# A change to a kernel

A Trainium2 kernel in Tile. Each change is traced through the code before it is run; then its result is given, and at the end why.

## The inputs

From the reference program:

~~~python
D_MODEL = 1024
BATCH = 1
SEQ = 256
DEPTH = 1
PLE_DIM = 256
EPS = 1e-6
SSD_HEADS = 16
SSD_HEAD_DIM = 64
SSD_INNER = SSD_HEADS * SSD_HEAD_DIM
SSD_GROUPS = 2
SSD_STATE = 64
SSD_CONV = 4
SSD_CHUNK = 128
SSD_CONV_CH = SSD_INNER + 2 * SSD_GROUPS * SSD_STATE
ATT_HEADS = 16
ATT_HEAD_DIM = 64
ATT_INNER = ATT_HEADS * ATT_HEAD_DIM
MOBA_BLOCK = 256
MOBA_TOPK = 3
MOBA_QCHUNK = 16
ROPE_THETA = 10000.0
IN_SPLITS = (SSD_INNER, SSD_CONV_CH, SSD_HEADS, ATT_INNER, ATT_INNER, ATT_INNER, D_MODEL, D_MODEL)
IN_WIDTH = 7440
N_GROUPS = 4
EXPERTS_PER_GROUP = 8
TOPK_IN_GROUP = 2
D_EXPERT = 256
kernel_name = "hybrid_ssd_moba_hiermoe_block"
~~~

The reference program's inputs, by name, type and shape:

~~~text
x: float32 [1, 256, 1024]
p: float32 [1, 1, 256, 256]
positions: int32 [1, 256]
attn_norm_w: float32 [1, 1024]
w_in: float32 [1, 1024, 7440]
conv_w: float32 [1, 4, 1280]
conv_b: float32 [1, 1280]
dt_bias: float32 [1, 16]
a_log: float32 [1, 16]
d_skip: float32 [1, 16]
ssd_norm_w: float32 [1, 1024]
w_ssd_out: float32 [1, 1024, 1024]
w_attn_out: float32 [1, 1024, 1024]
w_out: float32 [1, 1024, 1024]
moe_norm_w: float32 [1, 1024]
w_router_group: float32 [1, 1024, 4]
b_router_group: float32 [1, 4]
w_router_expert: float32 [1, 1024, 32]
b_router_expert: float32 [1, 32]
w_exp_gate: float32 [1, 4, 8, 1024, 256]
w_exp_up: float32 [1, 4, 8, 1024, 256]
w_exp_down: float32 [1, 4, 8, 256, 1024]
ple_norm_w: float32 [1, 1024]
w_ple: float32 [1, 256, 1024]
w_ple_gate: float32 [1, 1024, 1024]
final_norm_w: float32 [1024]
~~~

## The kernel

This version passes the check below. Parts that the changes do not touch are left out, as marked.

~~~python
from collections import deque
import numpy as np
import concourse.bass as bass
import concourse.tile as tile
from concourse import mybir
from concourse.bass import ds
F32 = mybir.dt.float32
F32R = mybir.dt.float32r
BF16 = mybir.dt.bfloat16
I32 = mybir.dt.int32
U32 = mybir.dt.uint32
AF = mybir.ActivationFunctionType
OP = mybir.AluOpType
AX = mybir.AxisListType
ET = mybir.EngineType
PSUM = bass.MemoryType.PSUM
DRAM = bass.MemoryType.DRAM
P = 128
D = 1024
S = 256
NT = S // P
NK = D // P
NE = 32
CAP = 32
PREFETCH = {100: 4, 108: 1, 130: 4, 140: 2, 150: 2, 158: 1, 168: 1, 170: 1, 171: 5}
SPLIT_AHEAD = 2
SPLIT_UNTIL = 32
LOAD_AHEAD = 4
LOAD_UNTIL = 26
NPRE = 25
FIRST = 1
SCORES_FIRST = 200
NT1 = ((6, 0), (7, 0))
OUT_ACT = 384
GU_ORDER = {(7, 1): ((0, 1, 2), (3,))}
EARLY_SPLITS = 5
SPLIT_FIRST = 260
PLE_AT = 72
EMBED_AT = 6
MAXOV = 16
EPS = 1e-6
NPAGE = 26
NQUART = 4
BIG = -1.0e30
MAGIC = 12582912.0
IN_CHUNKS = (
# ... lines 47 to 52 left out
def columns(widths):
    at, o = {}, 0
    for n, w in widths:
        at[n] = (o, w)
        o += w
    return at, o
CST, CSTW = columns((("slot1", 32), ("io32", 32), ("gid", 32), ("io16", 16), ("eid", 1), ("r32", 8)))
PAR, PARW = columns((("mnw", 8), ("pnw", 8), ("br", 36), ("even", 8)))
EARLY, EARLYW = columns((("triu", 128), ("zero", 128), ("cmask", 128), ("ones", 128), ("invf", 32),
                         ("cw", 40), ("cb", 10), ("snw", 8), ("dskip", 8), ("alog", 16), ("dtb", 16)))
CSAW = EARLY["cw"][0]
# ... lines 64 to 67 left out
    parts = []
    e = -2
    for _ in range(6):
# ... lines 71 to 76 left out
def split_row_blocks(w, cols):
    out = []
    for c0, cw in cols:
        for h in range(2):
            out.append(w[h * 512:(h + 1) * 512, c0:c0 + cw].reshape(4, P, cw).transpose(1, 0, 2).reshape(-1))
    return np.concatenate(out)
def rows_apart(w):
    e, r, c = w.shape
    return np.ascontiguousarray(w.reshape(e, r // P, P, c).transpose(0, 2, 1, 3)).reshape(e, r, c)
def feature_cols(v):
    return v.reshape(-1, P).T
def halves_apart(w):
    e, r, c = w.shape
    return np.ascontiguousarray(w.reshape(e, 2, P, 2, c // 2).transpose(0, 2, 3, 1, 4)).reshape(e, 2 * r, c // 2)
# ... lines 91 to 95 left out
    def put(n, v):
        m, d = (CST, c) if n in CST else (EARLY, ca)
        d[:, m[n][0]:m[n][0] + m[n][1]] = v
# ... lines 99 to 148 left out
def build(tc, nc, A, out):
    from contextlib import ExitStack
    with ExitStack() as ctx:
        ctx.enter_context(tc.manual_schedule(engines={ET.SP}))
        emit(ctx, tc, nc, A, out)
def emit(ctx, tc, nc, A, out):
    V, SC, PE, G, SP = nc.vector, nc.scalar, nc.tensor, nc.gpsimd, nc.sync
    kp = ctx.enter_context(tc.tile_pool(name="keep", bufs=1))
    sm = ctx.enter_context(tc.tile_pool(name="small", bufs=2))
    pgp = ctx.enter_context(tc.tile_pool(name="pages", bufs=NPAGE))
    qp = ctx.enter_context(tc.tile_pool(name="quarter", bufs=NQUART))
    psp = ctx.enter_context(tc.tile_pool(name="psum", bufs=1, space=PSUM))
    drp = ctx.enter_context(tc.tile_pool(name="dram", bufs=1, space=DRAM))
    def pg(shape, name, dt=F32):
        return pgp.tile([P] + shape, dt, tag="pg", name=name)
    def qt(shape, name, dt=F32):
        return qp.tile([P] + shape, dt, tag="qt", name=name)
    def acc(name, n=2):
        return [psp.tile([P, 512], F32, tag="acc", name=f"{name}_{i}", bufs=4) for i in range(n)]
    def ps1(shape, name, parts=P, dt=F32):
        return psp.tile([parts] + shape, dt, tag="s", name=name, bufs=2)
    def ps2(shape, name, parts=P, dt=F32):
        return psp.tile([parts] + shape, dt, tag="pt", name=name, bufs=1)
    def ps3(shape, name, parts=P):
        return psp.tile([parts] + shape, F32, tag="o", name=name, bufs=1)
    mm = lambda o, l, r, start, stop: PE.matmul(o, l, r, start=start, stop=stop, skip_group_check=True)
    def mmh(o, l, r, start, stop):
        with tc.high_priority(offset=FIRST):
            mm(o, l, r, start, stop)
    def late(f):
        return lambda *a, **k: tc.keep_in_program_order(f(*a, **k))
    cst = kp.tile([P, CSTW], F32, name="cst")
    par = kp.tile([P, PARW], F32, name="par")
    C = lambda n: cst[:, CST[n][0]:CST[n][0] + CST[n][1]]
    R = lambda n: par[:, PAR[n][0]:PAR[n][0] + PAR[n][1]]
    x_sb = pg([NT, D], "x_sb")
    early = pg([2048], "early")
    E_ = lambda n: early[:, EARLY[n][0]:EARLY[n][0] + EARLY[n][1]]
    eo = [EARLYW]
    def et(shape, parts=P):
        n = int(np.prod(shape))
        a = early[0:parts, eo[0]:eo[0] + n]
        eo[0] += n
        assert eo[0] <= 2048
        if len(shape) == 1:
            return a
        names = "abcd"[:len(shape)]
        return a.rearrange(f"p ({' '.join(names)}) -> p {' '.join(names)}", **dict(zip(names, shape)))
    xn = pg([NT, D], "xn")
    ident = kp.tile([P, P], F32, name="ident")
# ... lines 199 to 203 left out
    def spread(row, ones, name):
        for c, o in enumerate(acc(name)):
            mm(o, ones, row[0:1, 512 * c:512 * c + 512], True, True)
            SC.copy(row[:, 512 * c:512 * c + 512], o)
# ... lines 208 to 221 left out
    def w_load(b):
        n, h, src, off, cw = blocks[b]
        t = pg([4, cw], f"wr{b}")
        raws[b] = t
        tf = t.rearrange("p k c -> p (k c)")
        for o, n in ((0, 2 * cw), (2 * cw, 2 * cw)) if b == 0 else ((0, 4 * cw),):
            SP.dma_start(tf[:, o:o + n], bass.AP(tensor=A[src].tensor, offset=A[src].offset + off + o,
                                                 ap=[[4 * cw, P], [1, n]]))
    def split(hi, lo, raw, pieces, scales=None):
        n = raw.shape[1]
        if scales is not None:
            for i in range(n):
                sc = scales[:, i:i + 1]
                SC.activation(hi[:, i], raw[:, i], AF.Copy, scale=sc)
                V.scalar_tensor_tensor(lo[:, i], raw[:, i], sc, hi[:, i].bitcast(F32), op0=OP.mult, op1=OP.subtract)
            return
        st = n // pieces
        for i in range(pieces):
            split_rows(hi, lo, raw, slice(i * st, (i + 1) * st))
    def split_rows(hi, lo, raw, s):
        SC.copy(hi[:, s], raw[:, s])
        V.tensor_tensor(lo[:, s], raw[:, s], hi[:, s].bitcast(F32), op=OP.subtract)
    def w_split(b):
        cw = blocks[b][4]
        his[b], los[b] = pg([4, cw], f"wh{b}", F32R), pg([4, cw], f"wl{b}", F32R)
        with tc.high_priority(offset=SPLIT_FIRST if b > 2 else 1):
            split(his[b], los[b], raws.pop(b), 2)
# ... lines 249 to 251 left out
    pos_i = kp.tile([P, NT], I32, name="pos_i")
    rank_c = kp.tile([P, 2 * P], BF16, name="rank_c")
# ... lines 254 to 256 left out
    mhalf = kp.tile([P, 4], F32, name="mhalf")
    G.memset(xn[0:1, 1, 0:P], 1.0)
    G.memset(mhalf, -0.5)
    def rms_inv(ss, n, scale, eps, name, E=V):
        v = sm.tile([P, n], F32, name="v" + name, tag="rv")
        r = sm.tile([P, n], F32, name="r" + name, tag="rr")
        E.tensor_scalar(v, ss, scale, eps, op0=OP.mult, op1=OP.add)
        G.tensor_tensor(r, v, mhalf[:, 0:n], op=OP.pow)
        return r
    hT_hi, hT_lo = pg([NK, S], "hT_hi", F32R), pg([NK, S], "hT_lo", F32R)
    inv1 = {}
    def norm_factor(t):
        if t == 0:
            ss = sm.tile([P, 2], F32, name="ss0")
# ... lines 271 to 273 left out
            tot = sm.tile([P, 1], F32, name="tot0")
            V.tensor_tensor(tot, ss[:, 0:1], ss[:, 1:2], op=OP.add)
        else:
# ... lines 277 to 279 left out
            tot = sm.tile([P, 1], F32, name="tot1")
            SC.activation(pg([D], "sq1"), x_sb[:, t, :], AF.Square, accum_out=tot)
        inv1[t] = rms_inv(tot, 1, 1.0 / D, EPS, f"a{t}")
    def norm_scale(t):
        for j in range(2):
            s = slice(512 * j, 512 * j + 512)
            if t:
                SC.activation(xn[:, t, s], xn[:, t, s], AF.Copy, scale=inv1[t])
            else:
                V.scalar_tensor_tensor(xn[:, t, s], x_sb[:, t, s], inv1[t], anb[:, s], op0=OP.mult, op1=OP.mult)
    def norm_transpose(t, j, between=lambda: None):
        ts_ = slice(t * P, (t + 1) * P)
        pt = ps1([4, P], f"hTp{t}{j}")
        for k4 in range(4):
            k = 4 * j + k4
            PE.transpose(pt[:, k4, :], xn[:, t, k * P:(k + 1) * P], ident)
        between()
        ks = slice(4 * j, 4 * j + 4)
        SC.copy(hT_hi[:, ks, ts_], pt)
        V.tensor_tensor(hT_lo[:, ks, ts_], pt, hT_hi[:, ks, ts_].bitcast(F32), op=OP.subtract)
    start = tc.manual_schedule(engines={ET.PE, ET.Activation, ET.DVE})
    start.__enter__()
    def row_splits(b):
        his[b], los[b] = (pg([4, blocks[b][4]], f"w{i}{b}", F32R) for i in "hl")
        rows = iter(range(4))
        def some_rows():
            i = next(rows)
            split_rows(his[b], los[b], raws[b], slice(i, i + 1))
            if i == 3:
                raws.pop(b)
        return some_rows
# ... lines 311 to 320 left out
    CW = lambda tap, f: cwh[:, tap * 10 + f:tap * 10 + f + 1]
    CB = lambda f: cwh[:, 40 + f:41 + f]
    trig = {}
    def emit_trig():
        W = NT * 32
        work = pg([2048], "trig")
# ... lines 327 to 331 left out
        posf = sm.tile([P, NT], F32, name="posf", tag="posf")
# ... lines 333 to 340 left out
        V.tensor_scalar(rd, pr, MAGIC, MAGIC, op0=OP.add, op1=OP.subtract)
        V.tensor_tensor(pr, pr, rd, op=OP.subtract)
# ... lines 343 to 345 left out
        V.tensor_scalar(r2, q, MAGIC, MAGIC, op0=OP.add, op1=OP.subtract)
        V.tensor_tensor(q, q, r2, op=OP.subtract)
# ... lines 348 to 355 left out
    T = {}
# ... lines 357 to 398 left out
    def ensure(b, ahead=None):
        if ahead is None:
            ahead = SPLIT_AHEAD if b < SPLIT_UNTIL else 1
        while splitted[0] <= min(b + ahead, len(blocks) - 1):
            while loaded[0] <= min(splitted[0] + (LOAD_AHEAD if b < LOAD_UNTIL else 1), len(blocks) - 1):
                w_load(loaded[0])
                loaded[0] += 1
            w_split(splitted[0])
            splitted[0] += 1
    def conv_silu(ps, raw, u, f0, nf, name):
        for i in range(nf // 2):
            SC.copy(raw[:, 2 * i:2 * i + 2], ps[i])
        for f in range(nf):
            SC.activation(u[:, f, :], ps[f // 2][:, f % 2, :], AF.Identity, scale=CW(3, f0 + f), bias=CB(f0 + f))
        for f in range(nf):
            for d in (1, 2, 3):
                V.scalar_tensor_tensor(u[:, f, d:S], raw[:, f, 0:S - d], CW(3 - d, f0 + f), u[:, f, d:S],
                                       op0=OP.mult, op1=OP.add)
        SC.activation(raw, u, AF.Tanh)
        V.scalar_tensor_tensor(u, raw, 1.0, u, op0=OP.add, op1=OP.mult)
    def ev_bc():
        ssd_s = pg([4, 512], "ssd_s")
        T["ssd_s"] = ssd_s
        raw = ssd_s[:, 0].rearrange("p (f s) -> p f s", f=2)
        T["bc"] = ssd_s[:, 1].rearrange("p (f s) -> p f s", f=2)
        conv_silu(T.pop("ps_bc"), raw, T["bc"], 8, 2, "bc")
    def ev_x(c):
        if c == 0:
            T["xraw"] = pg([NK, S], "xraw")
            T["xs"] = pg([NK, S], "xsT")
        s = slice(4 * c, 4 * c + 4)
        conv_silu(T.pop(f"ps_x{c}"), T["xraw"][:, s], T["xs"][:, s], 4 * c, 4, f"x{c}")
        if c == 1:
            T.pop("xraw")
# ... lines 433 to 450 left out
    def ev_z(c):
        ps = T.pop(f"ps_z{c}")
        if c == 0:
            T["gz"] = pg([NK, S], "gz")
        for i in range(2):
            g = T["gz"][:, 4 * c + 2 * i:4 * c + 2 * i + 2]
            SC.activation(g, ps[i], AF.Tanh, scale=0.5)
            V.scalar_tensor_tensor(g, g, 1.0, ps[i], op0=OP.add, op1=OP.mult)
    def ev_g(n, c):
        ps = T.pop(f"ps_{n}{c}")
        if c == 0:
            T["t" + n] = pg([NK, S], "t" + n)
        for i in range(2):
            SC.activation(T["t" + n][:, 4 * c + 2 * i:4 * c + 2 * i + 2], ps[i], AF.Tanh, scale=0.5)
# ... lines 465 to 470 left out
        SC.activation(u, ab, AF.Exp, scale=-1.0)
        V.tensor_scalar(d, u, 2.0, None, op0=OP.add)
        V.reciprocal(d, d)
        V.tensor_tensor(s, u, d, op=OP.mult)
        V.tensor_tensor(z, s, s, op=OP.mult)
# ... lines 476 to 478 left out
        V.scalar_tensor_tensor(q, q, 2.0, s, op0=OP.add, op1=OP.mult)
# ... lines 480 to 486 left out
    def ssd():
# ... lines 488 to 505 left out
        scr = drp.tile([16, NT, P], F32, name="scr")
        SP.dma_start(scr, acT)
        LT = []
# ... lines 509 to 538 left out
        XC = pg([NT, D], "XC")
# ... lines 540 to 561 left out
        for _ in range(4):
# ... lines 563 to 583 left out
    def ssd_norm():
# ... lines 585 to 595 left out
        sc_ = sm.tile([P, 4], F32, name="ssqc", bufs=1)
        V.tensor_copy(sc_.rearrange("p (g t) -> p g t", g=2), pss[:, :, :, 0])
        inv = rms_inv(sc_, 4, 1.0 / 512, 4 * EPS, "ssd")
        for _ in range(3):
# ... lines 600 to 638 left out
    def attention():
# ... lines 640 to 642 left out
        def scores(f):
# ... lines 644 to 653 left out
            m, nm, su = (sm.tile([P, 4], F32, name=f"{n}{f}", tag=n, bufs=3) for n in ("m", "nm", "su"))
# ... lines 655 to 671 left out
        def trans(h):
            pt = ps2([3, P], f"eT{h}")
            for j in range(3):
                PE.transpose(pt[:, j, :], ex[h][:, j * P:(j + 1) * P], ident)
            (SC.copy if h % 2 else V.tensor_copy)(ex[h].rearrange("p (a b) -> p a b", a=3), pt)
        def pv(f):
# ... lines 678 to 686 left out
            del ex[2 * f], ex[2 * f + 1]
            SC.copy(OT_hi[:, f, :], o)
            V.tensor_tensor(OT_lo[:, f, :], o, OT_hi[:, f, :].bitcast(F32), op=OP.subtract)
        for f in range(9):
# ... lines 691 to 702 left out
    EW = {}
    PG_ORDER = [(0, 0), (0, 1), (1, 0), (1, 1)]
    pgraw, tail = [], {}
    nload = [0]
    def expert_load(e, w):
        if w[0] == "d":
            if w != "d1":
                EW["d", e] = pg([4, 512], f"wd{e}")
            r = slice(2 * int(w[1]), 2 * int(w[1]) + 2) if w[1:] else slice(0, 4)
            SP.dma_start(EW["d", e][:, r], A["w_d"][e].rearrange("(p r) d -> p r d", r=4)[:, r])
        else:
            t = pg([NK, 256], f"w{w}{e}")
            SP.dma_start(t, A["w_" + w][e].rearrange("(p k) f -> p k f", k=NK))
            EW[w, e] = t
    def ple_load():
        tail["wple"] = pg([2, D], "wple")
        SP.dma_start(tail["wple"], A["w_ple"].rearrange("(k p) d -> p k d", p=P))
    def rows_load():
        page = pg([D + 2 * NT * 256], "rows")
        tail["pin"] = page[:, 0:NT * 256].rearrange("p (t f) -> p t f", t=NT)
        SP.dma_start(tail["pin"], A["p"].rearrange("(t p) f -> p t f", p=P))
        tail["fnw"] = page[:, NT * 256:NT * 256 + D]
        SP.dma_start(tail["fnw"][0:1], A["fnw"])
        tail["pT"] = page[:, NT * 256 + D:].rearrange("p (k s) -> p k s", k=2)
        G.memset(tail["pT"][0:1, 0, 0:P], 1.0)
    def ple_gate_load(kh, c):
        raw = pg([4, 512], f"pgr{kh}{c}")
        SP.dma_start(raw.rearrange("p k c -> p (k c)"),
                     bass.AP(tensor=A["w_pg"].tensor, offset=A["w_pg"].offset + (2 * c + kh) * P * 2048,
                             ap=[[2048, P], [1, 2048]]))
        pgraw.append(raw)
    queue = deque((expert_load, 4 * q + j, w) for q in range(NE // 4) for w in "gud" for j in range(4))
    for _ in range(4):
        queue.pop()
    queue.extend((expert_load, NE - 4 + j, w) for w in ("d0", "d1") for j in range(4))
    queue.insert(PLE_AT, (ple_load,))
    queue.insert(PLE_AT, (rows_load,))
    queue.extend((ple_gate_load, kh, c) for kh, c in PG_ORDER[:2])
    def prefetch(n):
        for _ in range(min(n, len(queue))):
            f, *a = queue.popleft()
            f(*a)
            nload[0] += 1
    sides = deque()
    def step(n=1):
        for _ in range(n):
            while sides:
                try:
                    next(sides[0])
                    break
                except StopIteration:
                    sides.popleft()
    step_no = [0]
    PRE = PREFETCH
    def tick():
        step()
        step_no[0] += 1
        prefetch(PRE.get(step_no[0], 0))
    def run(gen):
        for _ in gen:
            tick()
    b = 0
    T["dtv"] = kp.tile([P, NT, 16], F32, name="dtv")
# ... lines 766 to 854 left out
    lg = kp.tile([P, NT, 40], F32, name="lg")
    G.memset(lg[:, :, 4:8], BIG)
    mk = kp.tile([P, NT, NE], BF16, name="mk")
    comb = kp.tile([P, NT, NE], F32, name="comb")
    rk1 = kp.tile([P, NT, NE], F32, name="rk1")
    fac = kp.tile([P, NT, 2], F32, name="fac")
    nov_i = kp.tile([1, 1], I32, name="nov")
    def tn(shape, name, dt=F32, bufs=2):
        return sm.tile([P] + shape, dt, name=name, tag=name.rstrip("01"), bufs=bufs)
    half = lambda c: slice(512 * c, 512 * c + 512)
    ssm = [kp.tile([P, 2 + t], F32, name=f"ssm{t}") for t in range(NT)]
    xmT, plg, invm, top = {}, {}, {}, {}
    def x_mid(t, a, n):
        s = slice(a, a + n)
        V.scalar_tensor_tensor(x_sb[:, t, s], psos[t, a][:, 0:n], 0.5, x_sb[:, t, s],
                               op0=OP.mult, op1=OP.add)
    def x_square(t, a, n, i):
        SC.activation(qt([n], f"sqm{t}{i}"), x_sb[:, t, a:a + n], AF.Square, accum_out=ssm[t][:, i:i + 1])
    def x_trans(t, k0, n):
        pt = ps1([n, P], f"xmT{t}{k0}")
        for i in range(n):
            PE.transpose(pt[:, i, :], x_sb[:, t, (k0 + i) * P:(k0 + i + 1) * P], ident)
        xT = qt([n, P], f"xmTs{t}{k0}")
        SC.copy(xT, pt)
        for i in range(n):
            xmT[t, k0 + i] = xT[:, i]
    def x_logits(t, ks):
        if ks[0] == 0:
            plg[t] = (ps2 if t else ps3)([64], f"plg{t}")
        for k in ks:
            mm(plg[t], xmT.pop((t, k)), wrw[:, k, :], k == 0, k == NK - 1)
    def x_inv(t):
        sst = tn([1], f"sst{t}")
        V.tensor_reduce(sst, ssm[t], axis=AX.X, op=OP.add)
        invm[t] = rms_inv(sst, 1, 1.0 / D, EPS, f"m{t}")
    def x_fac(t):
        V.tensor_scalar(fac[:, t, 0:1], invm[t], 0.5, None, op0=OP.mult)
        V.scalar_tensor_tensor(fac[:, t, 1:2], invm[t], 0.5, invm[t], op0=OP.mult, op1=OP.mult)
# ... lines 893 to 916 left out
    def rank(t):
        prk = (ps2 if t else ps3)([NE], f"prk{t}")
        if t:
            mm(prk, onesb, mk[:, 0, :], True, False)
        mm(prk, trisb, mk[:, t, :], t == 0, True)
        V.scalar_tensor_tensor(rk1[:, t, :], prk, 1.0, mk[:, t, :], op0=OP.add, op1=OP.mult)
# ... lines 923 to 936 left out
        V.scalar_tensor_tensor(gs, d2, 1.0, gs, op0=OP.add, op1=OP.mult)
        yield
        V.reciprocal(gs, gs)
        V.scalar_tensor_tensor(oh2, oh2, d2, oh1, op0=OP.mult, op1=OP.add)
        yield
        V.tensor_scalar(comb[:, t, :], oh2, gs, None, op0=OP.mult)
    def weave(*gens):
        gens = list(gens)
        while gens:
            for g in list(gens):
                try:
                    next(g)
                except StopIteration:
                    gens.remove(g)
# ... lines 951 to 961 left out
        for _ in range(4):
            yield
        V.tensor_reduce(total, pm, axis=AX.X, op=OP.add)
# ... lines 965 to 967 left out
    def select(sel, q, t):
        V.tensor_tensor(sel[:, t], rk1[:, t, 4 * q:4 * q + 4, None].to_broadcast([P, 4, CAP]),
                        C("slot1")[:, None, :].to_broadcast([P, 4, CAP]), op=OP.is_equal)
    def new_sel(q):
        return sm.tile([P, NT, 4, CAP], F32, name=f"sel{q}", tag="sel", bufs=2)
    def flat(sel, t):
        return sel[:, t].rearrange("p e c -> p (e c)")
    def gather_tiles(n, name):
        return [a[:, 0:4 * n].rearrange("p (k n) -> p k n", k=4) for a in acc("gat" + name)]
    def gather_mm(pgts, t, rhs):
        for k in range(NK):
            mm(pgts[k // 4][:, k % 4, :], x_sb[:, t, k * P:(k + 1) * P], rhs, t + k % 4 == 0, t == NT - 1)
    def gather_out(dst, pgts, ks, E):
        k, n = ks[0], len(ks)
        o = pgts[k // 4][:, k % 4:k % 4 + n]
        if E is V:
            V.tensor_tensor(dst(k, k + n), o, R("mnw")[:, k:k + n, None].to_broadcast(list(o.shape)), op=OP.mult)
        else:
            for i in range(n):
                SC.activation(dst(k + i, k + i + 1)[:, 0], o[:, i], AF.Copy, scale=R("mnw")[:, k + i:k + i + 1])
# ... lines 988 to 1007 left out
    first = choose(0)
    for _ in range(5):
# ... lines 1010 to 1037 left out
    for k in (0, 4):
        gather_out(lambda a, b: hT0[a // 4][:, a % 4:a % 4 + b - a], pgts, (k, k + 1), V)
        gather_out(lambda a, b: hT0[a // 4][:, a % 4:a % 4 + b - a], pgts, (k + 2, k + 3), SC)
    hTg[0] = (lambda k: hT0[k // 4][:, k % 4]), sel
    weave(combine(1))
    prefetch(NPRE - nload[0])
    middle.__exit__(None, None, None)
    for _ in count_rounds():
        pass
    pgts = psos = wrw = None
    def gather(dst, rhs_of, n, name, E=V):
        pgts = gather_tiles(n, name)
        for t in range(NT):
            gather_mm(pgts, t, rhs_of(t))
        gather_out(dst, pgts, range(4), V)
        gather_out(dst, pgts, range(4, 8), E)
    def gather_quad(q):
        if q == 1 or q % 2 == 0:
            hTg["page"] = pg([NK, 256], f"hTg{q}")
        g, sel = hTg["page"][:, :, P * (q % 2):P * (q % 2) + P], new_sel(q)
        for t in range(NT):
            select(sel, q, t)
        gather(lambda a, b: g[:, a:b], lambda t: flat(sel, t), P, str(q), SC)
        hTg[q] = (lambda k: g[:, k]), sel
    def factors(sel, n, name):
        pf = ps3([2], "pf" + name, parts=n)
        for t in range(NT):
            mm(pf, sel(t), fac[:, t, :], t == 0, t == NT - 1)
        f = sm.tile([P, 2], F32, name="f" + name, tag="f", bufs=2)
        V.tensor_copy(f[0:n], pf)
        return f
    def hidden(pgu, f, n, name, filler=lambda: None):
        hq = qt([512], "hq" + name)
        hd = hq[:, 0:256]
        SC.activation(hd[0:n], pgu[:, 0:256], AF.Tanh, scale=f[0:n, 0:1])
        V.scalar_tensor_tensor(hd[0:n], hd[0:n], 1.0, pgu[:, 0:256], op0=OP.add, op1=OP.mult)
        V.scalar_tensor_tensor(hd[0:n], hd[0:n], f[0:n, 1:2], pgu[:, 256:512], op0=OP.mult, op1=OP.mult)
        filler()
        pt = ps2([2, n], "hdT" + name)
        for c in range(2):
            PE.transpose(pt[:, c, :], hd[0:n, c * P:(c + 1) * P], ident[0:n, 0:n])
        hT = hq[:, 256:512].rearrange("p (c n) -> p c n", c=2)
        SC.copy(hT[:, :, 0:n], pt)
        return hT
    def weights_T(sq, sw, n, name):
        pw = ps2([NT, P], "swT" + name, parts=n)
        for t in range(NT):
            PE.transpose(pw[:, t, :], sq[:, t * n:(t + 1) * n], ident)
        sw = sw.rearrange("p (t n) -> p t n", t=NT)
        SC.copy(sw[0:n], pw)
        return sw
    ys = []
    def scatter(sw, y, n, name):
        before = ys[0] if ys else x_sb
        if not ys:
            ys.append(pg([NT, D], "y_sb"))
        for t in range(NT):
            for c, po in enumerate(acc(f"sca{name}{t}")):
                s = slice(512 * c, 512 * c + 512)
                mm(po, sw[0:n, t, :], y[c][0:n], True, True)
                V.tensor_tensor(ys[0][:, t, s], before[:, t, s], po, op=OP.add)
    def combine_weights(q, sel):
        sq = qt([512], f"selw{q}")
        for t in range(NT):
            V.tensor_tensor(sq[:, t * P:(t + 1) * P].rearrange("p (e c) -> p e c", e=4), sel[:, t],
                            comb[:, t, 4 * q:4 * q + 4, None].to_broadcast([P, 4, CAP]), op=OP.mult)
        sw = weights_T(sq, sq[:, 256:512], P, str(q))
        return sw, factors(lambda t: flat(sel, t), P, str(q))
    def down(q, n, py, hT):
        for c in range(2):
            for j in range(4):
                mm(py[n][32 * j:32 * j + 32, :], hT[:, c, 32 * j:32 * j + 32],
                   EW["d", 4 * q + j][:, 2 * n + c, :], c == 0, c == 1)
        if n:
            for j in range(4):
                EW.pop(("d", 4 * q + j))
    def quad(q, filler=lambda: None):
        if q:
            gather_quad(q)
        g, sel = hTg.pop(q)
        if q % 2:
            hTg.pop("page")
        es = range(4 * q, 4 * q + 4)
        pgu = ps1([512], f"gu{q}")
        for i, w in enumerate("gu"):
            if (q, i) == (7, 1):
                sw, f = combine_weights(q, sel)
            for js in GU_ORDER.get((q, i), ((0, 1, 2, 3),)):
                for k in range(NK):
                    for j in js:
                        mm(pgu[32 * j:32 * j + 32, 256 * i:256 * i + 256], g(k)[:, 32 * j:32 * j + 32],
                           EW[w, 4 * q + j][:, k, :], k == 0, k == NK - 1)
                for j in js:
                    EW.pop((w, 4 * q + j))
                prefetch(len(js) - (q == 0))
        if q == 0:
            g = None
            hT0.clear()
        if q < 7:
            sw, f = combine_weights(q, sel)
        hT = hidden(pgu, f, P, str(q), filler)
        if q == 7:
            return sw, hT
        py = acc(f"py{q}")
        down(q, 0, py, hT), down(q, 1, py, hT)
        prefetch(4)
        y = [qt([512], f"ye{q}{c}") for c in range(2)]
        for c in range(2):
            (V.tensor_copy if c else SC.copy)(y[c], py[c])
        scatter(sw, y, P, str(q))
    def overflow_rounds():
        nov = nc.values_load(nov_i, min_val=0, max_val=MAXOV - 1,
                             skip_runtime_bounds_check_because="512 choices fill at most 15 rounds beyond the first")
        with tc.If(nov > 0):
            with tc.For_i(0, nov, 1) as it:
                work = qt([512], "owork")
                pc = ps2([1], "ocnt", parts=NE)
                for t in range(NT):
                    mm(pc, mk[:, t, :], onesb[:, 0:1], t == 0, t == NT - 1)
                ind = work[0:NE, 0:8]
                cnt = tn([1], "ocn1")[0:NE]
                V.tensor_copy(cnt, pc)
# ... lines 1160 to 1162 left out
                V.tensor_copy(extb, ext)
                pb = ps2([1], "obase", parts=NE)
                mm(pb, trisb[0:NE, 0:NE], extb, True, True)
                base = tn([1], "obs")[0:NE]
                V.tensor_copy(base, pb)
                posr = work[0:NE, 8:16]
                V.tensor_scalar(posr, C("io16")[0:NE, 0:8], base, None, op0=OP.add)
                oh = work[0:NE, 128:128 + 8 * MAXOV].rearrange("p (r i) -> p r i", r=8)
                V.tensor_tensor(oh, C("io16")[0:NE, None, :].to_broadcast([NE, 8, MAXOV]),
                                posr[:, :, None].to_broadcast([NE, 8, MAXOV]), op=OP.is_equal)
                V.tensor_tensor(oh, oh, ind[:, :, None].to_broadcast([NE, 8, MAXOV]), op=OP.mult)
                rhs, rhsb = work[0:NE, 16:16 + 2 * MAXOV], work[0:NE, 48:48 + MAXOV].bitcast(BF16)
                V.tensor_reduce(rhs[:, 0:MAXOV], oh.rearrange("p r i -> p i r"), axis=AX.X, op=OP.add)
                V.tensor_scalar(rhs[:, 0:MAXOV], rhs[:, 0:MAXOV], C("eid")[0:NE], None, op0=OP.mult)
                V.tensor_tensor(oh, oh, C("r32")[0:NE, :, None].to_broadcast([NE, 8, MAXOV]), op=OP.mult)
                V.tensor_reduce(rhs[:, MAXOV:2 * MAXOV], oh.rearrange("p r i -> p i r"), axis=AX.X, op=OP.add)
                V.tensor_copy(rhsb, rhs)
                pl = ps2([2 * MAXOV], "olist")
                mm(pl, onesb[0:NE, :], rhsb, True, True)
                lst = work[:, 64:64 + 2 * MAXOV]
                V.tensor_copy(lst, pl)
                lsi = work[0:1, 16:16 + 2 * MAXOV].bitcast(I32)
                V.tensor_copy(lsi, pl[0:1, :])
                e = nc.values_load(lsi[0:1, ds(it, 1)], engines=[ET.SP, ET.DVE], min_val=0, max_val=NE - 1,
                                   skip_runtime_bounds_check_because="an index of an expert")
                cur = sm.tile([P, NT, 2], F32, name="ocur", bufs=1)
                off = sm.tile([P, 1], F32, name="ooff", bufs=1)
                V.tensor_copy(off, lst[:, ds(it + MAXOV, 1)])
                V.tensor_copy(cur[:, :, 0:1], rk1[:, :, ds(e, 1)])
                V.tensor_copy(cur[:, :, 1:2], comb[:, :, ds(e, 1)])
                so = work[:, 128:128 + NT * CAP].rearrange("p (t c) -> p t c", t=NT)
                slots = work[:, 96:96 + CAP]
                V.tensor_scalar(slots, C("slot1"), off, None, op0=OP.add)
                for t in range(NT):
                    V.tensor_scalar(so[:, t], slots, cur[:, t, 0:1], None, op0=OP.is_equal)
                    V.tensor_scalar(work[:, 192 + t * CAP:192 + (t + 1) * CAP], so[:, t], cur[:, t, 1:2], None, op0=OP.mult)
                g = qt([NK, CAP], "ohTg")
                gather(lambda a, b: g[:, a:b], lambda t: so[:, t], CAP, "o")
                pgu = ps1([512], "guo", parts=CAP)
                for i, w in enumerate(("w_g", "w_u")):
                    for k2 in range(0, NK, 2):
                        ow = qt([2, 256], f"o{w}{k2}")
                        SP.dma_start(ow, A[w][ds(e, 1)].rearrange("a (p k) f -> p (a k) f", k=NK)[:, k2:k2 + 2, :])
                        for k in range(2):
                            mm(pgu[:, 256 * i:256 * i + 256], g[:, k2 + k, :], ow[:, k, :], k2 + k == 0, k2 + k == NK - 1)
                g = ow = None
                sw = weights_T(work[:, 192:192 + NT * CAP], work[:, 256:512], CAP, "o")
                f = factors(lambda t: so[:, t], CAP, "o")
                hT = hidden(pgu, f, CAP, "o")
                for n in range(2):
                    s = slice(512 * n, 512 * n + 512)
                    py = ps1([512], f"pyo{n}", parts=CAP)
                    for c in range(2):
                        ow = qt([512], f"owd{n}{c}")
                        SP.dma_start(ow, A["w_d"][ds(e, 1)].rearrange("a (p r) d -> p (a r) d", r=4)[:, 2 * n + c, :])
                        mm(py, hT[:, c, 0:CAP], ow, c == 0, c == 1)
                    ow = None
                    y = qt([512], f"yo{n}")
                    SC.copy(y[0:CAP], py)
                    for t in range(NT):
                        po = acc(f"scao{n}{t}", 1)[0]
                        mm(po, sw[0:CAP, t, :], y[0:CAP], True, True)
                        V.tensor_tensor(ys[0][:, t, s], ys[0][:, t, s], po, op=OP.add)
    half = lambda c: slice(512 * c, 512 * c + 512)
    pe_ = {}
    def embed():
        pin, wple, pT = tail["pin"], tail.pop("wple"), tail["pT"]
        spread(tail["fnw"], pT[0:1, 0, 0:P], "fnw")
        ppt = ps2([2, S], "ppT")
        for k in range(2):
            for t in range(NT):
                PE.transpose(ppt[:, k, t * P:(t + 1) * P], pin[:, t, k * P:(k + 1) * P], ident)
        SC.copy(pT, ppt)
        pe_[0] = pg([NT, D], "pemb")
        for t in range(NT):
            for c in range(2):
                pp = acc(f"pp{t}{c}", 1)[0]
                for k in range(2):
                    mm(pp, pT[:, k, t * P:(t + 1) * P], wple[:, k, half(c)], k == 0, k == 1)
                SC.activation(pe_[0][:, t, half(c)], pp, AF.Copy, scale=0.5)
    for q in range(7):
        if q == EMBED_AT:
            embed()
        quad(q)
    while queue:
        prefetch(1)
    y_sb = ys[0]
    pe_ = pe_[0]
    end = tc.manual_schedule(engines={ET.PE, ET.Activation, ET.DVE, ET.Pool})
    end.__enter__()
    po = {}
    def scatter7(t, c):
        po[t, c] = acc(f"sca7{t}{c}", 1)[0]
        mm(po[t, c], sw[:, t, :], y[c], True, True)
    def add7(t, c):
        V.tensor_tensor(y_sb[:, t, half(c)], y_sb[:, t, half(c)], po.pop((t, c)), op=OP.add)
    x3_hi, x3_lo = pg([NK, S], "x3_hi", F32R), pg([NK, S], "x3_lo", F32R)
    def x3_T(t, j):
        pt = ps1([4, P], f"x3T{t}{j}")
        for k4 in range(4):
            k = 4 * j + k4
            PE.transpose(pt[:, k4, :], y_sb[:, t, k * P:(k + 1) * P], ident)
        d = (slice(None), slice(4 * j, 4 * j + 4), slice(t * P, (t + 1) * P))
        return d, pt
    def x3_out(d, pt):
        SC.copy(x3_hi[d], pt)
        V.tensor_tensor(x3_lo[d], pt, x3_hi[d].bitcast(F32), op=OP.subtract)
    gw = {}
    def gate_hi(kh, c, rows):
        if (kh, c) not in gw:
            gw[kh, c] = [pg([4, 512], f"pg{i}{kh}{c}", F32R) for i in "hl"]
        raw = pgraw[PG_ORDER.index((kh, c))]
        for i in rows:
            SC.activation(gw[kh, c][0][:, i], raw[:, i], AF.Copy, scale=R("pnw")[:, 4 * kh + i:4 * kh + i + 1])
    def gate_lo(kh, c, rows):
        hi, lo = gw[kh, c]
        raw = pgraw[PG_ORDER.index((kh, c))]
        for i in rows:
            sc = R("pnw")[:, 4 * kh + i:4 * kh + i + 1]
            V.scalar_tensor_tensor(lo[:, i], raw[:, i], sc, hi[:, i].bitcast(F32), op0=OP.mult, op1=OP.subtract)
    def gate_rows(kh, c, rows):
        gate_hi(kh, c, rows)
        gate_lo(kh, c, rows)
    pgate = {}
    def ple_gate(t, a, n, kh, passes=((0, 1, 2),)):
        if (t, a) not in pgate:
            pgate[t, a] = acc(f"pgate{t}{a}", 1)[0] if a < 768 else ps3([512], "pgateq")
        o = pgate[t, a][:, 0:n]
        ts_, s = slice(t * P, (t + 1) * P), slice(a % 512, a % 512 + n)
        hi, lo = gw[kh, a // 512]
        for ps in passes:
            for k4 in range(4):
                k = 4 * kh + k4
                for p in ps:
                    mm(o, (x3_lo if p == 1 else x3_hi)[:, k, ts_], (lo if p == 2 else hi)[:, k4, s],
                       k == p == 0, k == NK - 1 and p == 2)
    inv3 = {}
    def inverse3(t):
        ss = tn([1], f"ss3{t}")
        SC.activation(junk[:, t], y_sb[:, t, :], AF.Square, accum_out=ss)
        inv = rms_inv(ss, 1, 1.0 / D, EPS, f"p{t}")
        inv3[t] = tn([1], f"hinv{t}")
        V.tensor_scalar(inv3[t], inv, 0.5, None, op0=OP.mult)
    fnw = tail["fnw"]
    fin, ssf, fac3 = {}, {}, {}
    def gated(t, a, n):
        if t not in fin:
            fin[t], ssf[t] = pg([2, D], f"fin{t}"), []
        SC.activation(fin[t][:, 0, a:a + n], pgate[t, a][:, 0:n], AF.Tanh, scale=inv3[t])
    def add_gated(t, a, n, between=lambda: None):
        s = slice(a, a + n)
        th = fin[t][:, 0, s]
        V.scalar_tensor_tensor(th, th, 1.0, pe_[:, t, s], op0=OP.add, op1=OP.mult)
        between()
        V.tensor_tensor(y_sb[:, t, s], y_sb[:, t, s], th, op=OP.add)
    def squares(t, a, n):
        s = slice(a, a + n)
        ssf[t].append(tn([1], f"ssf{t}{a}", F32, 1))
        SC.activation(fin[t][:, 0, s], y_sb[:, t, s], AF.Square, accum_out=ssf[t][-1])
    def mean_square(t, i):
        u = tn([1], f"vf{t}{i}")
        V.tensor_scalar(u, ssf[t][i], 1.0 / D, fac3[t] if i else EPS, op0=OP.mult, op1=OP.add)
        fac3[t] = u
    def out_factor(t):
        r = tn([1], f"rf{t}")
        G.tensor_tensor(r, fac3[t], mhalf[:, 0:1], op=OP.pow)
        return r
    def times_fnw(t, a, n, E):
        s = slice(a, a + n)
        E.tensor_tensor(fin[t][:, 1, s], y_sb[:, t, s], fnw[:, s], op=OP.mult)
    def put_out(t, inv):
        for s in (slice(0, OUT_ACT), slice(OUT_ACT, D)):
            o = fin[t][:, 0, s]
            if s.start:
                V.tensor_scalar(o, fin[t][:, 1, s], inv, None, op0=OP.mult)
            else:
                SC.activation(o, fin[t][:, 1, s], AF.Copy, scale=inv)
            SP.dma_start(out[t * P:(t + 1) * P, s], o)
    sw, hT = quad(7)
    py = acc("py7")
    y = [qt([512], f"ye7{c}") for c in range(2)]
    for c in range(2):
        down(7, c, py, hT)
        (V.tensor_copy if c else SC.copy)(y[c], py[c])
        for t in range(NT):
            scatter7(t, c)
            add7(t, c)
    hT = None
    gate_hi(0, 0, range(4))
    end.__exit__(None, None, None)
    sw = y = None
    overflow_rounds()
    ple_gate_load(*PG_ORDER[2]), ple_gate_load(*PG_ORDER[3])
    end = tc.manual_schedule(engines={ET.PE, ET.Activation, ET.DVE, ET.Pool})
    end.__enter__()
    d00 = x3_T(0, 0)
    d10 = x3_T(1, 0)
    x3_out(*d00)
    gate_lo(0, 0, (0, 1))
    x3_out(*d10)
    gate_lo(0, 0, (2, 3))
    gate_hi(0, 1, range(4))
    ple_gate(0, 0, 512, 0, ((0, 1), (2,)))
    d01 = x3_T(0, 1)
    ple_gate(1, 0, 512, 0, ((0, 2), (1,)))
    d11 = x3_T(1, 1)
    gate_lo(0, 1, (0, 1))
    x3_out(*d01)
    gate_lo(0, 1, (2, 3))
    ple_gate(0, 512, 512, 0)
    x3_out(*d11)
    ple_gate(1, 512, 256, 0), ple_gate(1, 768, 256, 0)
    gate_rows(1, 0, range(4))
    junk = pg([NT, D], "junk3")
    inverse3(0), inverse3(1)
    ple_gate(0, 0, 512, 1)
    gate_rows(1, 1, range(4))
    gated(0, 0, 512)
# ... lines 1381 to 1383 left out
    mean_square(0, 0)
    ple_gate(0, 512, 512, 1)
    gated(0, 512, 512)
    add_gated(0, 512, 512)
    times_fnw(0, 512, 512, V)
    ple_gate(1, 0, 512, 1)
    gated(1, 0, 512)
    squares(0, 512, 512)
    ple_gate(1, 512, 256, 1)
    add_gated(1, 0, 512, between=lambda: mean_square(0, 1))
    inv = out_factor(0)
    times_fnw(1, 0, 512, V)
    gated(1, 512, 256)
    squares(1, 0, 512)
    ple_gate(1, 768, 256, 1)
    add_gated(1, 512, 256)
    gated(1, 768, 256)
    squares(1, 512, 256)
    mean_square(1, 0)
    add_gated(1, 768, 256, between=lambda: mean_square(1, 1))
    squares(1, 768, 256)
    times_fnw(1, 512, 512, V)
    mean_square(1, 2)
    put_out(0, inv)
    put_out(1, out_factor(1))
    end.__exit__(None, None, None)
def kernel(**inputs):
    import concourse.bacc as bacc
    from concourse.bass_utils import run_bass_kernel_spmd
    nc = bacc.Bacc("TRN2", target_bir_lowering=False, num_devices=1, dynamic_dma_scratch_size=128)
    arrays = lay_out(inputs)
    aps = {n: nc.dram_tensor("in_" + n, v.shape, mybir.dt.from_np(v.dtype), kind="ExternalInput").ap()
           for n, v in arrays.items()}
    out = nc.dram_tensor("out", (S, D), F32, kind="ExternalOutput").ap()
    with tile.TileContext(nc, schedule_with_timeline_sim=True) as tc:
        build(tc, nc, aps, out)
    r = run_bass_kernel_spmd(nc, [{"in_" + n: np.ascontiguousarray(v) for n, v in arrays.items()}], core_ids=[0])
    return r.results[0]["out"].reshape(1, S, D)
~~~

## The check

Each version is built for the chip and then run in the instruction-level simulator with its race detector on. The run must end, and the outputs must be finite and agree with the reference within bounds. A version can fail by a data race, a semaphore race, a deadlock, NaN or inf, wrong values, a read of memory that it has not written, or a refusal by the build. The simulator fills memory that was never written with NaN and refuses most reads of bytes that still belong to an earlier tile. Tile gives a tile its slot at its first write; tiles of one tag take their slots in the order in which the code first writes them, while other ready work may be reordered; a deadlock over slots is found when the kernel is built.

## Change 1, to the kernel above

~~~diff
--- before.py
+++ after.py
@@ -32,7 +32,6 @@
 SCORES_FIRST = 200
 NT1 = ((6, 0), (7, 0))
 OUT_ACT = 384
-GU_ORDER = {(7, 1): ((0, 1, 2), (3,))}
 EARLY_SPLITS = 5
 SPLIT_FIRST = 260
 PLE_AT = 72
@@ -711,9 +710,10 @@
             r = slice(2 * int(w[1]), 2 * int(w[1]) + 2) if w[1:] else slice(0, 4)
             SP.dma_start(EW["d", e][:, r], A["w_d"][e].rearrange("(p r) d -> p r d", r=4)[:, r])
         else:
-            t = pg([NK, 256], f"w{w}{e}")
-            SP.dma_start(t, A["w_" + w][e].rearrange("(p k) f -> p k f", k=NK))
-            EW[w, e] = t
+            if w[1:] != "1":
+                EW[w[0], e] = pg([NK, 256], f"w{w[0]}{e}")
+            r = slice(4 * int(w[1]), 4 * int(w[1]) + 4) if w[1:] else slice(0, NK)
+            SP.dma_start(EW[w[0], e][:, r], A["w_" + w[0]][e].rearrange("(p k) f -> p k f", k=NK)[:, r])
     def ple_load():
         tail["wple"] = pg([2, D], "wple")
         SP.dma_start(tail["wple"], A["w_ple"].rearrange("(k p) d -> p k d", p=P))
@@ -732,12 +732,12 @@
                              ap=[[2048, P], [1, 2048]]))
         pgraw.append(raw)
     queue = deque((expert_load, 4 * q + j, w) for q in range(NE // 4) for w in "gud" for j in range(4))
-    for _ in range(4):
+    for _ in range(8):
         queue.pop()
-    queue.extend((expert_load, NE - 4 + j, w) for w in ("d0", "d1") for j in range(4))
+    queue.extend((expert_load, NE - 4 + j, w) for w in ("u0", "u1", "d0", "d1") for j in range(4))
     queue.insert(PLE_AT, (ple_load,))
     queue.insert(PLE_AT, (rows_load,))
-    queue.extend((ple_gate_load, kh, c) for kh, c in PG_ORDER[:2])
+    queue.extend((ple_gate_load, kh, c) for kh, c in PG_ORDER)
     def prefetch(n):
         for _ in range(min(n, len(queue))):
             f, *a = queue.popleft()
@@ -1066,13 +1066,12 @@
         f = sm.tile([P, 2], F32, name="f" + name, tag="f", bufs=2)
         V.tensor_copy(f[0:n], pf)
         return f
-    def hidden(pgu, f, n, name, filler=lambda: None):
-        hq = qt([512], "hq" + name)
+    def hidden(pgu, f, n, name, hq=None):
+        hq = qt([512], "hq" + name) if hq is None else hq
         hd = hq[:, 0:256]
         SC.activation(hd[0:n], pgu[:, 0:256], AF.Tanh, scale=f[0:n, 0:1])
         V.scalar_tensor_tensor(hd[0:n], hd[0:n], 1.0, pgu[:, 0:256], op0=OP.add, op1=OP.mult)
         V.scalar_tensor_tensor(hd[0:n], hd[0:n], f[0:n, 1:2], pgu[:, 256:512], op0=OP.mult, op1=OP.mult)
-        filler()
         pt = ps2([2, n], "hdT" + name)
         for c in range(2):
             PE.transpose(pt[:, c, :], hd[0:n, c * P:(c + 1) * P], ident[0:n, 0:n])
@@ -1111,7 +1110,7 @@
         if n:
             for j in range(4):
                 EW.pop(("d", 4 * q + j))
-    def quad(q, filler=lambda: None):
+    def quad(q, between=lambda: None):
         if q:
             gather_quad(q)
         g, sel = hTg.pop(q)
@@ -1122,20 +1121,20 @@
         for i, w in enumerate("gu"):
             if (q, i) == (7, 1):
                 sw, f = combine_weights(q, sel)
-            for js in GU_ORDER.get((q, i), ((0, 1, 2, 3),)):
-                for k in range(NK):
-                    for j in js:
-                        mm(pgu[32 * j:32 * j + 32, 256 * i:256 * i + 256], g(k)[:, 32 * j:32 * j + 32],
-                           EW[w, 4 * q + j][:, k, :], k == 0, k == NK - 1)
-                for j in js:
-                    EW.pop((w, 4 * q + j))
-                prefetch(len(js) - (q == 0))
+            for k in range(NK):
+                for j in range(4):
+                    mm(pgu[32 * j:32 * j + 32, 256 * i:256 * i + 256], g(k)[:, 32 * j:32 * j + 32],
+                       EW[w, 4 * q + j][:, k, :], k == 0, k == NK - 1)
+            for j in range(4):
+                EW.pop((w, 4 * q + j))
+            prefetch(4 - (q == 0))
         if q == 0:
-            g = None
             hT0.clear()
         if q < 7:
             sw, f = combine_weights(q, sel)
-        hT = hidden(pgu, f, P, str(q), filler)
+        g = None
+        between()
+        hT = hidden(pgu, f, P, str(q))
         if q == 7:
             return sw, hT
         py = acc(f"py{q}")
@@ -1145,12 +1144,15 @@
         for c in range(2):
             (V.tensor_copy if c else SC.copy)(y[c], py[c])
         scatter(sw, y, P, str(q))
-    def overflow_rounds():
-        nov = nc.values_load(nov_i, min_val=0, max_val=MAXOV - 1,
-                             skip_runtime_bounds_check_because="512 choices fill at most 15 rounds beyond the first")
+    def load_rounds():
+        return nc.values_load(nov_i, min_val=0, max_val=MAXOV - 1,
+                              skip_runtime_bounds_check_because="512 choices fill at most 15 rounds beyond the first")
+    def overflow_rounds(nov):
+        page = pg([4, 512], "opage")
         with tc.If(nov > 0):
             with tc.For_i(0, nov, 1) as it:
-                work = qt([512], "owork")
+                work, hq, y = (page[:, i] for i in range(3))
+                g = page[:, 3, 0:256].rearrange("p (k c) -> p k c", k=NK)
                 pc = ps2([1], "ocnt", parts=NE)
                 for t in range(NT):
                     mm(pc, mk[:, t, :], onesb[:, 0:1], t == 0, t == NT - 1)
@@ -1196,28 +1198,26 @@
                 for t in range(NT):
                     V.tensor_scalar(so[:, t], slots, cur[:, t, 0:1], None, op0=OP.is_equal)
                     V.tensor_scalar(work[:, 192 + t * CAP:192 + (t + 1) * CAP], so[:, t], cur[:, t, 1:2], None, op0=OP.mult)
-                g = qt([NK, CAP], "ohTg")
                 gather(lambda a, b: g[:, a:b], lambda t: so[:, t], CAP, "o")
-                pgu = ps1([512], "guo", parts=CAP)
+                pgu = acc("guo", 1)[0][0:CAP]
                 for i, w in enumerate(("w_g", "w_u")):
                     for k2 in range(0, NK, 2):
                         ow = qt([2, 256], f"o{w}{k2}")
                         SP.dma_start(ow, A[w][ds(e, 1)].rearrange("a (p k) f -> p (a k) f", k=NK)[:, k2:k2 + 2, :])
                         for k in range(2):
                             mm(pgu[:, 256 * i:256 * i + 256], g[:, k2 + k, :], ow[:, k, :], k2 + k == 0, k2 + k == NK - 1)
-                g = ow = None
+                ow = None
                 sw = weights_T(work[:, 192:192 + NT * CAP], work[:, 256:512], CAP, "o")
                 f = factors(lambda t: so[:, t], CAP, "o")
-                hT = hidden(pgu, f, CAP, "o")
+                hT = hidden(pgu, f, CAP, "o", hq)
                 for n in range(2):
                     s = slice(512 * n, 512 * n + 512)
-                    py = ps1([512], f"pyo{n}", parts=CAP)
+                    py = acc(f"pyo{n}", 1)[0][0:CAP]
                     for c in range(2):
                         ow = qt([512], f"owd{n}{c}")
                         SP.dma_start(ow, A["w_d"][ds(e, 1)].rearrange("a (p r) d -> p (a r) d", r=4)[:, 2 * n + c, :])
                         mm(py, hT[:, c, 0:CAP], ow, c == 0, c == 1)
                     ow = None
-                    y = qt([512], f"yo{n}")
                     SC.copy(y[0:CAP], py)
                     for t in range(NT):
                         po = acc(f"scao{n}{t}", 1)[0]
@@ -1243,13 +1243,20 @@
     for q in range(7):
         if q == EMBED_AT:
             embed()
+            nov = load_rounds()
         quad(q)
     while queue:
         prefetch(1)
     y_sb = ys[0]
     pe_ = pe_[0]
-    end = tc.manual_schedule(engines={ET.PE, ET.Activation, ET.DVE, ET.Pool})
-    end.__enter__()
+    in_order = lambda: tc.manual_schedule(engines={ET.PE, ET.Activation, ET.DVE, ET.Pool})
+    ends = [in_order()]
+    ends[-1].__enter__()
+    def other_rounds():
+        ends.pop().__exit__(None, None, None)
+        overflow_rounds(nov)
+        ends.append(in_order())
+        ends[-1].__enter__()
     po = {}
     def scatter7(t, c):
         po[t, c] = acc(f"sca7{t}{c}", 1)[0]
@@ -1338,38 +1345,39 @@
             else:
                 SC.activation(o, fin[t][:, 1, s], AF.Copy, scale=inv)
             SP.dma_start(out[t * P:(t + 1) * P, s], o)
-    sw, hT = quad(7)
+    sw, hT = quad(7, other_rounds)
     py = acc("py7")
     y = [qt([512], f"ye7{c}") for c in range(2)]
-    for c in range(2):
-        down(7, c, py, hT)
-        (V.tensor_copy if c else SC.copy)(y[c], py[c])
-        for t in range(NT):
-            scatter7(t, c)
-            add7(t, c)
-    hT = None
+    down(7, 0, py, hT)
+    SC.copy(y[0], py[0])
+    for t in range(NT):
+        scatter7(t, 0)
+        add7(t, 0)
+    d00 = x3_T(0, 0)
+    x3_out(*d00)
+    down(7, 1, py, hT)
+    d10 = x3_T(1, 0)
+    SC.copy(y[1], py[1])
+    x3_out(*d10)
+    for t in range(NT):
+        scatter7(t, 1)
     gate_hi(0, 0, range(4))
-    end.__exit__(None, None, None)
-    sw = y = None
-    overflow_rounds()
-    ple_gate_load(*PG_ORDER[2]), ple_gate_load(*PG_ORDER[3])
-    end = tc.manual_schedule(engines={ET.PE, ET.Activation, ET.DVE, ET.Pool})
-    end.__enter__()
-    d00 = x3_T(0, 0)
-    d10 = x3_T(1, 0)
-    x3_out(*d00)
     gate_lo(0, 0, (0, 1))
-    x3_out(*d10)
+    add7(0, 1)
     gate_lo(0, 0, (2, 3))
+    add7(1, 1)
+    hT = sw = y = py = None
     gate_hi(0, 1, range(4))
-    ple_gate(0, 0, 512, 0, ((0, 1), (2,)))
+    ple_gate(0, 0, 512, 0, ((0, 1),))
+    ple_gate(1, 0, 512, 0, ((0, 1),))
     d01 = x3_T(0, 1)
-    ple_gate(1, 0, 512, 0, ((0, 2), (1,)))
+    ple_gate(0, 0, 512, 0, ((2,),))
     d11 = x3_T(1, 1)
+    ple_gate(1, 0, 512, 0, ((2,),))
     gate_lo(0, 1, (0, 1))
     x3_out(*d01)
     gate_lo(0, 1, (2, 3))
-    ple_gate(0, 512, 512, 0)
+    ple_gate(0, 512, 512, 0, ((0, 1), (2,)))
     x3_out(*d11)
     ple_gate(1, 512, 256, 0), ple_gate(1, 768, 256, 0)
     gate_rows(1, 0, range(4))
@@ -1406,7 +1414,7 @@
     mean_square(1, 2)
     put_out(0, inv)
     put_out(1, out_factor(1))
-    end.__exit__(None, None, None)
+    ends.pop().__exit__(None, None, None)
 def kernel(**inputs):
     import concourse.bacc as bacc
     from concourse.bass_utils import run_bass_kernel_spmd
~~~

### Trace

1. Hunks in order.
- `GU_ORDER` removed.
- `expert_load`: g/u may load in halves, `EW[w[0], e]`, tag "pg".
- `queue`: pops 8, adds u0, u1, d0, d1 for experts 28 to 31 and all four `ple_gate_load`.
- `hidden`: optional `hq`, `filler` gone.
- `quad`: plain k/j loops, `prefetch(4 - (q == 0))`, `between()` before `hidden`.
- `load_rounds` split off; new "pg" tile `opage` holds `work`, `hq`, `y`, `g`.
- Loop `pgu` and `py` move from tag "s" to tag "acc".
- `nov` read at q == 6; `other_rounds` runs the overflow inside `quad(7)`.
- Tail reordered around `down(7, c)`, `x3_T`, `gate_hi`, `gate_lo`, `ple_gate`; `ends.pop()` closes.

2. Queue indices. 96 - 8 + 16 + 2 + 4 = 110 entries: 0..71 quads 0 to 5, 72 rows, 73 ple, 74..85 quad 6, 86..89 g7, 90..93 u0, 94..97 u1, 98..101 d0, 102..105 d1, 106..109 gate pages. `prefetch(NPRE - nload[0])` gives 25. Quad 0 adds 3+3+4, to 35; each later quad adds 12: 47, 59, 71, 83, 95, 107. Quad q needs entries below 12q+12: quad 5 starts at 83 and needs 72. `embed` at 95 needs 72 and 73, present. Quad 6 starts at 95 and needs up to 85. `while queue` drains 107..109. Entries 0..89 are unchanged, so every load is traced before its use.

3. Half loads. "u0": `w[1:]` is "0", a page is allocated, r = 0:4. "u1": no allocation, r = 4:8, same key `("u", e)`. "g": r = 0:8. All eight k rows are written before `EW[w, 4 * q + j][:, k, :]` reads them. `pgraw` fills in `PG_ORDER` order, matching `PG_ORDER.index`.

4. Can the 26 "pg" slots serve the new first-write order? -free: In code order near the end: pemb (in `embed`), hTg6, then during quad 6 only d7 (4 pages, entries 98..101) and gate page 106, and behind quad 6 gate pages 107..109; u1 and d1 take no page. Pages live when the last gate page is written, with their release:
- y_sb, rows (`fnw`), pemb: 3, to the end.
- hTg6: 1, shared by quads 6 and 7.
- g7, u7, d7: 12.
- four `pgr`: 4.
That is 20, and 21 with `x_sb`, which the block's gather still reads. Quad 6's twelve pages and `wple` free on work that needs no later page. Entry 106 is traced after `down(6, 1)`; at worst the SP queue stalls until quad 6's g/u pages free, and those matmuls need only hTg6 and loads issued earlier. At hTg6's write: y_sb, rows, pemb, 12 of quad 6, g7 4, u7 4, x_sb and hTg6 give 25, with `wple` released by `embed`'s matmuls; entries 90..93 allocate as u28..u31 did. Then `opage`: g7, u7 and hTg6 free after the `pgu` matmuls, leaving 3 + 4 + 4 + 1 = 12, and 13 with `x_sb`, which the block reads. Tail: x3 2, gw 8, junk 1, fin 2 gives at most 24. Other long-lived pages in the omitted lines are not visible; the margin is 2 or more.

5. `opage` is created outside `tc.If` and first written inside the loop, only when nov > 0. No code outside the block reads it, so a skipped block leaves no unwritten read. How the builder places a slot for an outer tile first written in a loop is not visible, and the Trainium skill does not say. Inside, the slices are disjoint: `work` 0:512, `hq` 512:1024, `y` 1024:1536, `g` 1536:1792 floats; k=8 gives c=32=CAP. `gather_out` writes all of `g` before the matmuls. `hd[0:32]` is written before its transpose, `hT[:, :, 0:32]` before `mm(py, hT[:, c, 0:CAP], ...)`. `y[0:CAP]` is rewritten for n=1 after n=0's scatter matmuls, a write-after-read on one tile that Tile tracks.

6. Slots held across the block, which runs as a unit. From `quad(7)`: `pgu` "gu7" holds one "s" slot; the loop no longer uses `ps1`, so no conflict. "qt": `selw7` (as `sw`) holds 1 of 4; the loop's only quarters are `ow`, each freed by its matmuls, so 3 suffice. Tag "f" (bufs 2): f7 stays live for `hidden`, the loop's `fo` takes the other slot. "pt": `swT7` is copied out by `SC.copy(sw[0:n], pw)` earlier; "o": `pf7` is copied out. "acc": `sca6*` are finished; in the loop gat 2, `guo` 1, then `pyo` 1 and `scao` 1, with `guo` released after `hidden`. Never above 4.

7. Data in the moved block. It adds into `ys[0]`, which holds quads 0 to 6; `add7` adds quad 7 afterwards, and the sums commute. Both precede `x3_T` on the same columns. `nov_i` is written in `count_rounds` (left out), drained before the quad loop, so `load_rounds` at q == 6 follows it in trace order. `guo` in one bank: i=1's start clears the bits after the i=0 group has finished, data kept, per the Trainium skill page "PSUM — Partial Sum Buffer". The same holds for `gu7`, each j in its own quadrant.

8. Tail "acc" order with manual scheduling. py7_0, py7_1, sca700, sca710 fill 4 slots. py7_0 frees on `SC.copy(y[0], py[0])`; sca700 and sca710 on `add7`. py7_1 is first written at `down(7, 1)`. `scatter7(0, 1)`, `scatter7(1, 1)` then hold 2, py7_1 frees on its copy. pgate00 and pgate10 take the other two; pgate(0,512) and pgate(1,512) come after `add7(0, 1)`, `add7(1, 1)`. (1,768) uses `ps3`. Four at most.

9. Tail "s" and cross-engine cycles. gu7 frees in `hidden`. x3T00, x3T10 alternate; `d01` needs x3T00's slot, freed by `x3_out(*d00)`; `d11` needs x3T10's, freed by `x3_out(*d10)`. ACT order: copy y[1], x3 copy d10, `gate_hi`; DVE: x3_lo d10, `gate_lo`, `add7(0, 1)`, `gate_lo`, `add7(1, 1)`. Each waits only on work earlier in the trace. "qt": selw7, hq7, ye70, ye71 equal 4.

10. Reads in the tail. `x3_T(t, 0)` reads columns 0:512 after `add7(t, 0)`; `x3_T(t, 1)` after `add7(t, 1)`. `ple_gate(t, 0, 512, 0, ((0, 1),))` reads x3 k 0..3 and `hi` of gw(0,0), both written; start fires at k=0, p=0. The later `((2,),)` pass adds `lo`, with transposes in between going to other banks, so the bits stay set. Each gate still gets passes 0, 1, 2 for both kh.

11. Weighing. No fault appears in the printed lines. The riskiest new access is `opage`, written only inside the loop, closed for data by the slices `page[:, i]` being written before each read; slot pressure is closed by `acc("guo", 1)` and `hq` leaving "s" and "qt". The remaining risks are a slot deadlock or a build refusal around that block. The forecast is a pass.

Verdict before the run: it passes the check (chance of passing: 66 in 100).

### Result

The version deadlocked.

~~~text
DeadlockException: Deadlock detected!
Tile ow_g0_4622 (needed by I-4548, BassTileConditionalBlock from kernel.py::1152) is waiting for a slot of tag 'qt' of pool 'quarter' (bufs=4); only 1 of that tag's slots is held (by selw7_4502), but this control-flow block can't start until as many are free as its body uses.
If the tiles on a line above must be live at the same time, raise bufs= for their tag or give some of them another tag.
  line 1426, in kernel: with tile.TileContext(nc, schedule_with_timeline_sim=True) as tc:
~~~

## Trying a fix

The message says that the conditional block of line 1152, `with tc.If(nov > 0):`, cannot start: its body needs tag 'qt' (bufs=4) for `ow` tiles such as ow_g0_4622, and selw7_4502 holds one slot. Step 6 let the body manage with three. The body writes 12 `ow` tiles in rotation, eight for g and u and four for d, so its need is likely all four. `combine_weights` writes selw7 at `(q, i) == (7, 1)`; its half `sw` is read only by `scatter7`, after `hidden`. The change's `between()` runs `other_rounds` between the two, so the slot cannot free before the block. The repair is to empty the tag at `between()`. Computing the weights afterwards does so without a fifth quarter or another page; nothing else printed holds a quarter there.

~~~diff
--- before.py
+++ after.py
@@ -1120,6 +1120,4 @@
         pgu = ps1([512], f"gu{q}")
         for i, w in enumerate("gu"):
-            if (q, i) == (7, 1):
-                sw, f = combine_weights(q, sel)
             for k in range(NK):
                 for j in range(4):
@@ -1131,8 +1129,7 @@
         if q == 0:
             hT0.clear()
-        if q < 7:
-            sw, f = combine_weights(q, sel)
         g = None
         between()
+        sw, f = combine_weights(q, sel)
         hT = hidden(pgu, f, P, str(q))
         if q == 7:
~~~

At the block no quarter is live, and tag "f" is free too. Afterwards selw7, hq7, ye70 and ye71 make four. The inputs `sel`, `comb` and `fac` stay live and the body only reads `comb`; gu7 stays in tag "s", which the body does not use. "pt" and "o" tiles are copied out in order. The open risk is a second fault hidden by this one: `opage`, created outside the block and first written inside it, or a page shortage. Chance of passing: 77 in 100.

The patched version passed the check.

The run confirms that with `combine_weights(7)` behind the block the build finds slots for every tile and the check passes; the patched version was not run on a chip. By itself it does not show how many "qt" slots the body claims, but the message of the first run does: with one of four held, three were free and the block still waited, so the body claims all four. The patch cures the fault. It gives up computing quad 7's weights ahead of the u matmuls. The body only reads `fac` as well, in `factors`. No other printed place needs mending.

## Why change 1 failed

The message states the rule: a control-flow block cannot start until as many slots of a tag are free as its body uses. A tile that is written before the block and last read by work that has to follow the block, as selw7 is here, cannot give up its slot while the block waits. The wait can never end if the body needs that slot too, as it does here. Before the change, `overflow_rounds()` ran after `scatter7`, `add7` and `sw = y = None`, so the whole tag was free at the block's entry.

On a chip. The build stops while the instructions are being ordered, so no program exists and nothing reaches a chip.

The trace in hindsight. Step 6 reached the right place and closed it wrongly: "the loop's only quarters are `ow`, each freed by its matmuls, so 3 suffice." It assumed that the block takes slots one at a time as its tiles are written, although the step itself opened with "the block, which runs as a unit".

The printed code gave the numbers to compare. The change had moved `pgu`, `py`, `work`, `hq`, `y` and `g` off "s" and "qt", which left `ow` as the body's only user of "qt", but with far more tiles than the tag has slots.

Step 11's claim that slot pressure is closed is false for "qt". In step 4, 3 + 4 + 4 + 1 omits `selw7` rightly, since it is a quarter. Its tail bound of 24 also holds: 3 + 4 + 4 without `opage`, whose last use is in the block, plus 2 + 8 + 1 + 2. Its closing "the margin is 2 or more" does not fit hTg6's write, since its own count of 25 there leaves 1 of the 26 slots.

To carry over. When a `tc.If` or `tc.For_i` block moves to a point where an outer tile stays live across it, list each tag the body allocates from. For a tag of which the body uses no tile that already holds a slot, as `qt` here, compare the free slots at entry with the number of tiles of that tag that the body uses, up to `bufs`, rather than with its peak of live tiles.
